# A change to a kernel

A Trainium2 kernel in raw Bass. Each change is traced through the code before it is run; then its result is given, and at the end why.

## The inputs

From the reference program:

~~~python
D_MODEL = 1024
BATCH = 1
SEQ = 512
DEPTH = 2
HEAD_DIM = 64
N_HEADS = D_MODEL // HEAD_DIM
N_MIXERS = 4
GROUP_HEADS = N_HEADS // N_MIXERS
GROUP_WIDTH = GROUP_HEADS * HEAD_DIM
D_FF = 4 * D_MODEL
NORM_EPS = 1e-6
Q_BLOCK = 128
NEG_INF = -1e30
FORCE = 1e30
TINY = 1e-30
N_BUCKETS = 32
MAX_DISTANCE = 128
N_BIAS_HEADS = 3 * GROUP_HEADS
MOBA_BLOCK = 256
MOBA_TOPK = 3
MOBA_Q_CHUNK = 64
NSA_KV_DIM = HEAD_DIM
CMP_LEN = 32
CMP_STRIDE = 16
CMP_HIDDEN = 256
SLC_LEN = 64
SLC_TOPN = 4
WINDOW = 512
DIFF_HALF = HEAD_DIM // 2
SPLIT_SIZES = ((GROUP_WIDTH,) * 3
               + (GROUP_WIDTH,) * 3
               + (GROUP_WIDTH,)
               + (NSA_KV_DIM,) * 6
               + (3 * GROUP_HEADS,)
               + (GROUP_WIDTH,) * 3)
D_IN = sum(SPLIT_SIZES)
D_FF_2 = 2816
D_POOL = 256
POOL_WINDOWS = (2, 4, 8, 16)
POOL_GROUP = D_POOL // len(POOL_WINDOWS)
D_CONV = 256
CONV_WIDTH = 3
NA_HEADS = 8
NA_HEAD_DIM = 64
D_NA = NA_HEADS * NA_HEAD_DIM
def setup_inputs(seed=0):
    out = dict(first_inputs(seed))
    for name, value in second_inputs(seed + 1).items():
        if name != "x":
            out[name + "_2"] = value
    return out
def setup_inputs(seed=0):
    import zlib
    import numpy as np
    out = dict(_drawn_inputs(seed))
    spreads = {}
    factors = {'cmp_pos_k': 23.094,
     'cmp_pos_v': 3.044,
     'diff_lambda': 15.2,
     'pool_scale_2': 3.249,
     'rpb_2': 64.0}
    for name, (base, spread) in spreads.items():
        noise = np.random.default_rng([zlib.crc32(name.encode()), seed]).standard_normal(out[name].shape)
        drawn = base * np.exp(spread * noise) if base else spread * noise
        out[name] = jnp.asarray(drawn.astype(out[name].dtype))
    for name, factor in factors.items():
        out[name] = (out[name] * factor).astype(out[name].dtype)
    return out
~~~

## The kernel

This version passes the check below. Parts that the changes do not touch are left out, as marked.

~~~python
import math
from contextlib import ExitStack
import numpy as np
import concourse.bass as bass
from concourse import mybir
ALU = mybir.AluOpType
ACT = mybir.ActivationFunctionType
AX = mybir.AxisListType
F32 = mybir.dt.float32
F32R = mybir.dt.float32r
P = 128
DEPTH = 2
SEQ = 512
D_MODEL = 1024
NT = SEQ // P
NC = D_MODEL // P
HEAD = 64
HEADS = 4
GROUP = HEADS * HEAD
PAIRS = HEADS // 2
D_FF = 4 * D_MODEL
D_FF2 = 2816
NORM_EPS = 1e-6
LN_EPS = 1e-5
TINY = 1e-30
NEG = -1e30
N_BUCKETS, MAX_DISTANCE = 32, 128
CMP_LEN, CMP_STRIDE, CMP_HIDDEN = 32, 16, 256
N_CMP = (SEQ - CMP_LEN) // CMP_STRIDE + 1
CMP_PAD = 32
SLC_LEN, SLC_TOPN = 64, 4
N_SLC = SEQ // SLC_LEN
DIFF_HALF = HEAD // 2
ALPHA = (2.0 * DEPTH) ** 0.25
POOL_WINDOWS = (2, 4, 8, 16)
GRID_W = 64
GRID_H = SEQ // GRID_W
NA_HEADS, NA_PAIRS = 8, 4
NA_COLS = 16
RPB_W = 2 * NA_COLS - 1
RPB_H = 2 * GRID_H - 1
RPB_PAD = 32
RPB_SIZE = NA_HEADS * GRID_H * RPB_W + 2 * RPB_PAD
NA_TILES = ((0, 2), (0, 3), (1, 3), (2, 2))
NA_KEYS = [n * P for _, n in NA_TILES]
NA_REACH = 3 * NA_COLS
NA_EDGE = 2 * NA_COLS
NA_BIAS = GRID_H * (NA_REACH + 2 * NA_EDGE)
assert GRID_W == NT * NA_COLS and NA_COLS * GRID_H == P
PART = 8
# ... lines 51 to 53 left out
SLOTS = 4
BLOCKS_AT = 12 * SEQ
PIECE = NC * P
R_ATT, R_CMP, R_OUT = 2, 2, NC // SLOTS
R_UP, R_DOWN = PART // SLOTS, NC // SLOTS
ROUND_SB, ROUND_MB, ROUND_DF, ROUND_CMP = 0, R_ATT, 2 * R_ATT, 3 * R_ATT
ROUND_OUT = ROUND_CMP + R_CMP
ROUND_MLP = ROUND_OUT + R_OUT
R_PART1 = R_UP + R_DOWN
ROUNDS1 = ROUND_MLP + PARTS1 * R_PART1
R_GU = [2 * n // SLOTS for n in PARTS2]
ROUNDS_FFN = sum(R_GU) + len(PARTS2) * R_DOWN
ROUND_PROJ = ROUNDS_FFN
ROUND_NA = ROUND_PROJ + 1
# ... lines 68 to 71 left out
GP_SETUP = NC // 2
GP_OUT = 3 * R_ATT * 2
GP_MLP = GP_OUT + NC // 2
GP_PART1 = (PART + NC) // 2
GPS1 = GP_MLP + PARTS1 * GP_PART1
GP_FFN = sum(PARTS2) + len(PARTS2) * NC // 2
GP_PROJ = GP_FFN
GP_NA = GP_PROJ + 2
# ... lines 80 to 87 left out
ST_FINAL = 1 + DEPTH * STAGES1
# ... lines 89 to 91 left out
ST_END = ST_B2 + DEPTH * STAGES2
T5_LOADS = 3 * PAIRS
LAG = 3
STATS = 8
U = 2 * NT
MAPS_MB, MAPS_DF, MAPS_NS = 0, 2 * U, 6 * U
MAPS1 = 10 * U
NORM_MB, NORM_NS = 0, 2 * U
NORMS1 = 6 * U
TR_SB, TR_MB, TR_DF, TR_NS = 0, 2 * U, 4 * U, 6 * U
TRS1 = 10 * U
def columns(**widths):
    at, out = 0, {}
    for name, w in widths.items():
        out[name] = (at, at + w)
        at += w
    return out, at
CONST, CONST_W = columns(ident=P, ones=P, neg_rows=12, head_ones=P, strict=SEQ, cover=N_SLC, past=NT * N_SLC,
# ... lines 110 to 113 left out
def emit(nc, x_in, weights, const_in, bucket_in, par1_in, par2_in, table_in, rpb_in, out):
    with ExitStack() as ctx:
        def sb(name, shape, dtype=F32):
            return ctx.enter_context(nc.sbuf_tensor(name, shape, dtype))
        def sem(name):
            return ctx.enter_context(nc.semaphore(name))
        bias_scratch = nc.dram_tensor("bias_scratch", (12, P, SEQ + P), F32, kind="Internal").ap()
# ... lines 121 to 127 left out
        const = sb("const", [P, CONST_W])
        par1 = sb("par1", [P, PAR1_W])
        par2 = sb("par2", [P, PAR2_W])
        with ExitStack() as hidden_ctx:
            hidH = hidden_ctx.enter_context(nc.sbuf_tensor("hidH", [P, PART, SEQ], F32R))
            hidL = hidden_ctx.enter_context(nc.sbuf_tensor("hidL", [P, PART, SEQ], F32R))
        with ExitStack() as blocks_ctx:
            blocks_ctx.enter_context(nc.sbuf_tensor("below_blocks", [P, BLOCKS_AT], F32))
            blkH = blocks_ctx.enter_context(nc.sbuf_tensor("blkH", [P, CMP_LEN + 1, HEAD], F32R))
            blkL = blocks_ctx.enter_context(nc.sbuf_tensor("blkL", [P, CMP_LEN + 1, HEAD], F32R))
# ... lines 138 to 140 left out
        def c(name):
            return const[:, CONST[name][0]:CONST[name][1]]
        def p1(name):
            return par1[:, PAR1[name][0]:PAR1[name][1]]
        def p2(name):
            return par2[:, PAR2[name][0]:PAR2[name][1]]
        ident, ones = c("ident"), c("ones")
        space = big[:, :].rearrange("p (f s) -> p f s", s=SEQ)
        place = [0]
        def cut(n):
            place[0] += n
            assert place[0] <= 32 * SEQ
            return big[:, place[0] - n:place[0]]
# ... lines 154 to 175 left out
        def flat2(a):
            return a[:, :, :].rearrange("p t d -> p (t d)")
# ... lines 178 to 180 left out
        def sb_unit(bufs, hh, t):
            at = P * t * (t + 1) // 2
            return bufs[hh][:, at:at + (t + 1) * P]
# ... lines 184 to 194 left out
        def bit(n):
            place2[0] += n
            assert place2[0] <= 1024
            return small[:, place2[0] - n:place2[0]]
# ... lines 199 to 220 left out
        def bank(name):
            return ctx.enter_context(nc.psum_tensor(name, [P, SEQ], F32))
        acc = [bank("acc0"), bank("acc1")]
        scp = [bank("score0"), bank("score1")]
        trp = [bank("trans0"), bank("trans1")]
        outp, spare = bank("outp"), bank("spare")
        w_loaded = [sem(f"w_loaded{s}") for s in range(SLOTS)]
        pieces_done = sem("pieces_done")
        evacuated = [sem("evacuated0"), sem("evacuated1")]
        const_rest = sem("const_rest")
        const_loaded, x_loaded, table_loaded = sem("const_loaded"), sem("x_loaded"), sem("table_loaded")
        par_loaded, rpb_loaded = sem("par_loaded"), sem("rpb_loaded")
# ... lines 233 to 258 left out
            sem("ns_turned"), sem("blocks_ready"), sem("hid_copied"), sem("hid_sq"),
            sem("hid_poly"), sem("hid_exp"), sem("gelu_ready"))
        cmp_kv, cmp_copied, cmp_scores, cmp_shift, cmp_exp, pc_ready, pc_turned, pc_copied, imp_ready = (
            sem("cmp_kv"), sem("cmp_copied"), sem("cmp_scores"), sem("cmp_shift"), sem("cmp_exp"),
            sem("pc_ready"), sem("pc_turned"), sem("pc_copied"), sem("imp_ready"))
        gate_exp = sem("gate_exp")
        silu_ready = sem("silu_ready")
        pooled, pool_mm = sem("pooled"), sem("pool_mm")
        out_turned, out_copied = sem("out_turned"), sem("out_copied")
        def big_pad(n, wide):
            return prob[:, :, :].rearrange("p b s -> p (b s)")[:, n * wide:(n + 1) * wide]
        block = ctx.enter_context(nc.Block())
        def settle(eng, *waits):
            waits = [(s, eng.compute_val(value)) for s, value in waits]
            eng.wait_ge(const_loaded, 16)
            for s, value in waits:
                eng.wait_ge(s, value)
        def begin(eng, stage):
            settle(eng, *[(end, stage) for end in (pe_end, act_end, dve_end, pool_end)])
        def finish(eng, end):
            eng.drain().then_inc(end, 1)
        @block.sync
        def _(sp):
            first = CONST["neg_rows"][1]
            sp.dma_start(const[:, 0:first], const_in[:, 0:first]).then_inc(const_loaded, 16)
            sp.dma_start(space[:, 0:2 * NT, :].rearrange("p (t h) s -> p t (h s)", t=NT),
                         x_in.rearrange("(t p) d -> p t d", p=P)).then_inc(x_loaded, 16)
            def piece(offset, width, slot, split):
                if split is not None:
                    sp.wait_ge(split_done, split)
                sp.dma_start(wraw[:, slot, 0:width], bass.AP(weights.tensor, offset, [[width, P], [1, width]])
                             ).then_inc(w_loaded[slot], 16)
            size = P * PIECE
            for s in range(SLOTS):
                piece(s * size, PIECE, s, None)
            sp.dma_start(const[:, first:], const_in[:, first:]).then_inc(const_rest, 16)
            with sp.Fori(1, DEPTH * ROUNDS1) as r:
                for s in range(SLOTS):
                    piece(r * (SLOTS * size) + s * size, PIECE, s, r * SLOTS + s - SLOTS + 1)
            ffn = []
            for n, r_gu in zip(PARTS2, R_GU):
                ffn += [(r_gu, PIECE), (R_DOWN, n * P)]
            runs = ffn + [(1 + NA_PAIRS + R_OUT, PIECE)] + ffn
            layer_size = sum(k * SLOTS * P * w for k, w in runs)
            with sp.Fori(0, DEPTH) as layer:
                at, rounds = DEPTH * ROUNDS1 * SLOTS * size, ROUND_B2
                for k, w in runs:
                    with sp.Fori(0, k) as r:
                        for s in range(SLOTS):
                            piece(layer * layer_size + r * (SLOTS * P * w) + (at + s * P * w), w, s,
                                  layer * (ROUNDS2 * SLOTS) + r * SLOTS + ((rounds - 1) * SLOTS + s + 1))
                    at += k * SLOTS * P * w
                    rounds += k
            for s in range(SLOTS):
                last = DEPTH * (ROUNDS1 * SLOTS * size + layer_size)
                piece(last + s * size, PIECE, s, (ROUND_B2 + DEPTH * ROUNDS2 - 1) * SLOTS + s + 1)
        @block.tensor
        def _(pe):
            def product(slot, rnd, accum, n=NC, hi=opH, lo=opL, ready=None):
                pe.wait_ge(split_done, rnd * SLOTS + slot + 1)
                for k in range(n):
                    if ready is not None:
                        pe.wait_ge(*ready(k))
                    w = slice(k * P, (k + 1) * P)
                    pe.matmul(accum[:, :], wH[:, slot, w], hi[:, k, :], start=k == 0, stop=False)
                    pe.matmul(accum[:, :], wH[:, slot, w], lo[:, k, :], start=False, stop=False)
                    mm = pe.matmul(accum[:, :], wL[:, slot, w], hi[:, k, :], start=False, stop=k == n - 1)
                mm.then_inc(pieces_done, 1)
            def group(j, rnd, gp, n=NC, hi=opH, lo=opL, ready=None):
                pe.wait_ge(evacuated[j % 2], gp + j // 2)
                product(j, rnd, acc[j % 2], n, hi, lo, ready)
            def four(rnd, gp, n=NC, hi=opH, lo=opL, ready=None):
                for j in range(SLOTS):
                    group(j, rnd, gp, n, hi, lo, ready if j == 0 else None)
            def down(rounds, gps, hids, n):
                for r in range(R_DOWN):
                    four(r + rounds, r * 2 + gps, n, hidH, hidL,
                         (lambda k: (hid_ready, hids + k + 1)) if r == 0 else None)
            def op_ready(n):
                return lambda k: ((op_lo, op_lo_pool)[k % 2], n * (NC // 2) + (k // 2 + 1))
            def norm(n):
                settle(pe, (stat_ready, n + 1))
                pe.matmul(scp[0][:, :], ones, stat, start=True, stop=True).then_inc(summed, 1)
                finish(pe, pe_end)
            def layer_norm(n):
                settle(pe, (ln_stat_ready, n + 1))
                pe.matmul(scp[0][:, :], ones, stat, start=True, stop=True).then_inc(ln_summed, 1)
                for k in range(NC):
                    pe.wait_ge(ln_squared, n * NC + k + 1)
                    mm = pe.matmul(scp[1][:, :], ones, squares[:, k, :], start=k == 0, stop=k == NC - 1)
                mm.then_inc(ln_var, 1)
                finish(pe, pe_end)
            def project(it, rnd, gp, ready=None):
                group(0, rnd, gp, ready=ready)
                group(1, rnd, gp)
                pe.wait_ge(qk_ready, it + 1)
                def rest():
                    pe.wait_ge(v_ready, it + 1)
                    for t in range(NT):
                        mm = pe.transpose(spare[:, t * P:(t + 1) * P], vT[:, t * P:(t + 1) * P], ident)
                    mm.then_inc(v_turned, 1)
                    group(3, rnd, gp)
                    pe.wait_ge(v_copied, it + 1)
                return {1: lambda: group(2, rnd, gp), 2: rest}
            def turn_probs(m, width, tb):
                if m >= 2:
                    pe.wait_ge(pt_ready, tb + m - 1)
                for j in range(width // P):
                    mm = pe.transpose(trp[m % 2][:, j * P:(j + 1) * P], m_prob[0][:, j * P:(j + 1) * P], ident)
                mm.then_inc(transposed, 1)
            m_prob = [None]
            def apply_values(m, tb, hh, t, width, values, first=True, last=True, extra=None):
                pe.wait_ge(pt_ready, tb + m + 1)
                o = outp[HEAD * hh:HEAD * (hh + 1), t * P:(t + 1) * P]
                if extra is not None:
                    pe.matmul(o, extra[0], extra[1], start=True, stop=False)
                n = width // P
                for j in range(n):
                    mm = pe.matmul(o, values(j), probT[:, m % 2, j * P:(j + 1) * P],
                                   start=first and extra is None and j == 0, stop=last and j == n - 1)
                mm.then_inc(pv_done, 1)
            def softmax_maps(mb, nb, tb, maps, after={}):
                n = len(maps)
                for i in range(n + LAG + 1):
                    if i < n:
                        q, k, width = maps[i][:3]
                        if i >= 2:
                            pe.wait_ge(biased, mb + i - 1)
                        pe.matmul(scp[i % 2][:, 0:width], q, k, start=True, stop=True).then_inc(scores_ready, 1)
                    turned, applied = i - LAG, i - LAG - 1
                    if 0 <= turned < n:
                        pe.wait_ge(normed, nb + turned + 1)
                        m_prob[0] = prob[:, turned % 4, :]
                        turn_probs(turned, maps[turned][2], tb)
                    if applied >= 0:
                        _, _, width, args = maps[applied]
                        apply_values(applied, tb, width=width, **args)
                    if i in after:
                        after[i]()
            def half_of(a, hh):
                return a[HEAD * hh:HEAD * (hh + 1)]
            def q_tile(hh, t):
                return half_of(qT, hh)[:, t * P:(t + 1) * P]
            def v_head(hh):
                return lambda j: v_nat[:, j, HEAD * hh:HEAD * (hh + 1)]
            def stick_breaking(layer, pair):
                it = layer * 6 + pair
                after = project(it, layer * ROUNDS1 + pair + ROUND_SB, layer * GPS1 + pair * 2 + GP_SETUP,
                                op_ready(layer * SPLITS1))
                ub, tb = layer * (2 * U) + pair * U, layer * TRS1 + pair * U + TR_SB
                units = [(hh, t) for hh in range(2) for t in range(NT)]
                for i, (hh, t) in enumerate(units):
                    if i >= 2:
                        pe.wait_ge(sb_z, ub + i - 1)
                    pe.matmul(scp[i % 2][:, 0:(t + 1) * P], q_tile(hh, t), half_of(kT, hh)[:, 0:(t + 1) * P],
                              start=True, stop=True).then_inc(sb_scores, 1)
                for step in (1, 2):
                    after[step]()
                for i in range(U + 1):
                    if i < U:
                        hh, t = units[i]
                        if t == 0:
                            pe.wait_ge(sb_prob, layer * 4 + pair * 2 + hh + 1)
                        m_prob[0] = sb_unit(sb_t, hh, t)
                        turn_probs(i, (t + 1) * P, tb)
                    if i >= 1:
                        hh, t = units[i - 1]
                        apply_values(i - 1, tb, hh, t, (t + 1) * P, v_head(hh))
                finish(pe, pe_end)
            def moba(layer, pair):
                it = layer * 6 + pair + 2
                after = project(it, layer * ROUNDS1 + pair + ROUND_MB,
                                layer * GPS1 + pair * 2 + (GP_SETUP + 2 * R_ATT))
                softmax_maps(layer * MAPS1 + pair * U + MAPS_MB, layer * NORMS1 + pair * U + NORM_MB,
                             layer * TRS1 + pair * U + TR_MB,
                             [(q_tile(hh, t), half_of(kT, hh)[:, 0:(t + 1) * P], (t + 1) * P,
                               dict(hh=hh, t=t, values=v_head(hh))) for hh in range(2) for t in range(NT)], after)
                finish(pe, pe_end)
            def differential(layer, pair):
# ... lines 438 to 444 left out
                for i in range(U + LAG + 1):
                    if i < U:
                        hh, t = units[i]
                        for half in range(2):
# ... lines 449 to 452 left out
                            pe.matmul(scp[half][:, 0:(t + 1) * P], qT[at:at + DIFF_HALF, t * P:(t + 1) * P],
                                      kT[at:at + DIFF_HALF, 0:(t + 1) * P], start=True, stop=True
                                      ).then_inc(scores_ready, 1)
                    turned, applied = i - LAG, i - LAG - 1
# ... lines 457 to 465 left out
                pe.wait_ge(df_sq, layer * PAIRS + pair + 1)
                pe.matmul(spare[:, :], c("head_ones"), score[:, 0, :], start=True, stop=True).then_inc(df_sum, 1)
                finish(pe, pe_end)
            def nsa_select(layer):
                rnd = layer * ROUNDS1 + ROUND_CMP
                for i, to in ((1, acc[0]), (2, acc[1]), (3, spare)):
                    for t in range(NT):
                        mm = pe.transpose(to[:, t * P:(t + 1) * P], side[:, i, t * P:(t + 1) * P], ident)
                    mm.then_inc(ns_turned, 1)
                pe.wait_ge(blocks_ready, layer + 1)
# ... lines 476 to 489 left out
                settle(pe, (hid_out, layer + 1))
                for h in range(2):
                    mm = pe.transpose(scp[1][:, h * HEAD:(h + 1) * HEAD], rows[0:HEAD, 1, h * P:(h + 1) * P],
                                      ident[0:HEAD, 0:HEAD])
                mm.then_inc(hid_turned, 1)
                pe.wait_ge(gelu_ready, layer * 2 + 2)
                for half in range(2):
                    for h in range(2):
                        pe.matmul(half_of(scp[0], half)[:, 0:N_CMP], p1("w2k")[:, h * HEAD:(h + 1) * HEAD],
                                  gx[:, h, 0:N_CMP], start=h == 0, stop=h == 1)
                for h in range(2):
                    mm = pe.matmul(scp[1][:, 0:HEAD], h1v[:, h, :, :].rearrange("p a b -> p (a b)"),
                                   p1("w2v")[:, h * HEAD:(h + 1) * HEAD], start=h == 0, stop=h == 1)
                mm.then_inc(cmp_kv, 1)
                pe.wait_ge(cmp_copied, layer + 1)
                for t in range(NT):
                    for pair in range(PAIRS):
                        at = (t * PAIRS + pair) * 2 * CMP_PAD
                        mm = pe.matmul(trp[0][:, at:at + 2 * CMP_PAD], side[:, 4 + pair, t * P:(t + 1) * P],
                                       kc_diag[:, :], start=True, stop=True)
                mm.then_inc(cmp_scores, 1)
                for n, src, to in ((0, pc, trp[1]), (1, pcg, trp[0])):
                    pe.wait_ge(pc_ready, layer * 2 + n + 1)
                    for t in range(NT):
                        mm = pe.transpose(to[:, t * P:(t + 1) * P], src[:, t, :, :].rearrange("p a b -> p (a b)"),
                                          ident)
                    mm.then_inc(pc_turned, 1)
                    if n == 0:
                        pe.wait_ge(pc_copied, layer * 2 + 1)
                        for t in range(NT):
                            mm = pe.matmul(scp[0][:, t * N_SLC:(t + 1) * N_SLC], pcT[:, t * P:(t + 1) * P],
                                           c("cover"), start=True, stop=True)
                        mm.then_inc(imp_ready, 1)
                finish(pe, pe_end)
            def nsa_pair(layer, pair):
                pe.wait_ge(pair_ready, layer * PAIRS + pair + 1)
                maps = []
                for hh in range(2):
                    for t in range(NT):
                        cols = slice(0, (t + 1) * P)
                        maps.append((q_tile(hh, t), half_of(side[:, 1, :], hh)[:, cols], (t + 1) * P,
                                     dict(hh=hh, t=t, values=lambda j: vs_nat[:, j, HEAD:2 * HEAD], last=False,
                                          extra=(vc_pair[:, HEAD * hh:HEAD * (hh + 1)],
                                                 pcT[:, t * P:(t + 1) * P]))))
                        maps.append((q_tile(hh, t), half_of(side[:, 2, :], hh)[:, cols], (t + 1) * P,
                                     dict(hh=hh, t=t, values=lambda j: vw_nat[:, j, HEAD:2 * HEAD], first=False)))
                softmax_maps(layer * MAPS1 + pair * (2 * U) + MAPS_NS, layer * NORMS1 + pair * (2 * U) + NORM_NS,
                             layer * TRS1 + pair * (2 * U) + TR_NS, maps)
                finish(pe, pe_end)
            def neighbourhood(layer, pair):
                it = layer * NA_PAIRS + pair + DEPTH * 6
                after = project(it, layer * ROUNDS2 + pair + (ROUND_B2 + ROUND_NA),
                                layer * GPS2 + pair * 2 + (GP_B2 + GP_NA))
                softmax_maps(layer * (4 * U) + pair * U + DEPTH * MAPS1, layer * (4 * U) + pair * U + DEPTH * NORMS1,
                             layer * (4 * U) + pair * U + DEPTH * TRS1,
                             [(q_tile(hh, t), half_of(kT, hh)[:, k0 * P:(k0 + n) * P], n * P,
                               dict(hh=hh, t=t, values=lambda j, hh=hh, k0=k0: v_head(hh)(k0 + j)))
                              for hh in range(2) for t, (k0, n) in enumerate(NA_TILES)], after)
                finish(pe, pe_end)
            def ffn(split, rounds, gps, hids):
                for part, (r_gu, n) in enumerate(zip(R_GU, PARTS2)):
                    with pe.Fori(0, r_gu) as r:
                        four(r + rounds, r * 2 + gps, ready=op_ready(split) if part == 0 else None)
                    down(rounds + r_gu, gps + n, hids, n)
                    rounds, gps, hids = rounds + r_gu + R_DOWN, gps + n + NC // 2, hids + n
                finish(pe, pe_end)
            pe.wait_ge(const_loaded, 16)
            pe.wait_ge(x_loaded, 16)
            for k in range(NC):
                if k >= 2:
                    pe.wait_ge(evacuated[k % 2], k // 2)
                for t in range(NT):
                    at = t * D_MODEL + k * P
                    mm = pe.transpose(acc[k % 2][:, t * P:(t + 1) * P], big[:, at:at + P], ident)
                mm.then_inc(x_turned, 1)
            pe.wait_ge(table_loaded, 32)
            pe.matmul(scp[0][0:12, 0:SEQ], tab33[:, :], bucket[:, 0:SEQ], start=True, stop=True)
            pe.matmul(scp[1][0:12, 0:P], tab33[:, :], bucket[:, SEQ:SEQ + P], start=True, stop=True
                      ).then_inc(vec_ready, 1)
            pe.wait_ge(vec_copied, 1)
            finish(pe, pe_end)
            with pe.Fori(0, DEPTH) as layer:
                stage = layer * STAGES1 + 1
                norm(layer * 2)
                with pe.Fori(0, PAIRS) as pair:
                    stick_breaking(layer, pair)
                with pe.Fori(0, PAIRS) as pair:
                    moba(layer, pair)
                with pe.Fori(0, PAIRS) as pair:
                    differential(layer, pair)
                begin(pe, stage + ST_NSA)
                nsa_select(layer)
                with pe.Fori(0, PAIRS) as pair:
                    begin(pe, stage + pair + ST_NSP)
                    nsa_pair(layer, pair)
                with pe.Fori(0, R_OUT) as r:
                    four(layer * ROUNDS1 + r + ROUND_OUT, layer * GPS1 + r * 2 + (GP_SETUP + GP_OUT),
                         ready=op_ready(layer * SPLITS1 + 1))
                finish(pe, pe_end)
                norm(layer * 2 + 1)
                with pe.Fori(0, PARTS1) as part:
                    rounds = layer * ROUNDS1 + part * R_PART1 + ROUND_MLP
                    gps = layer * GPS1 + part * GP_PART1 + (GP_SETUP + GP_MLP)
                    with pe.Fori(0, R_UP) as r:
                        four(r + rounds, r * 2 + gps, ready=op_ready(layer * SPLITS1 + 2))
                    down(rounds + R_UP, gps + PART // 2, layer * (PARTS1 * PART) + part * PART, PART)
                finish(pe, pe_end)
            norm(2 * DEPTH)
            with pe.Fori(0, DEPTH) as layer:
                stage = layer * STAGES2 + ST_B2
                rounds, gps = layer * ROUNDS2 + ROUND_B2, layer * GPS2 + GP_B2
                hids = layer * (2 * sum(PARTS2)) + DEPTH * PARTS1 * PART
                ffn(layer * SPLITS2 + (SPLIT_B2 - 1), rounds, gps, hids)
                layer_norm(layer * 3)
                four(rounds + ROUND_PROJ, gps + GP_PROJ, ready=op_ready(layer * SPLITS2 + SPLIT_B2))
                finish(pe, pe_end)
                with pe.Fori(0, NA_PAIRS) as pair:
                    neighbourhood(layer, pair)
                begin(pe, stage + ST_POOL)
                for i in range(2):
                    settle(pe, (pooled, layer * 2 + i + 1))
                    for g in range(2):
                        mm = pe.matmul(half_of(scp[i], g)[:, :], half_of(p2("pool_w"), g)[:, i * HEAD:(i + 1) * HEAD],
                                       half_of(side[:, i, :], g), start=True, stop=True)
                    mm.then_inc(pool_mm, 1)
                finish(pe, pe_end)
                with pe.Fori(0, R_OUT) as r:
                    four(rounds + r + ROUND_OUT2, gps + r * 2 + GP_OUT2,
                         ready=op_ready(layer * SPLITS2 + (SPLIT_B2 + 1)))
                finish(pe, pe_end)
                layer_norm(layer * 3 + 1)
                ffn(layer * SPLITS2 + (SPLIT_B2 + 2), rounds + ROUND_FFN2, gps + GP_FFN2, hids + sum(PARTS2))
                layer_norm(layer * 3 + 2)
            begin(pe, ST_END)
            for n in range(2 * NT):
                t, half = n // 2, n % 2
                if n >= 2:
                    pe.wait_ge(out_copied, n - 1)
                for k in range(NC // 2):
                    mm = pe.transpose(acc[n % 2][:, k * P:(k + 1) * P],
                                      xT[:, half * NC // 2 + k, t * P:(t + 1) * P], ident)
                mm.then_inc(out_turned, 1)
        @block.scalar
        def _(act):
            def copy(to, src, scale=1.0):
                return act.activation(to, src, ACT.Copy, scale=scale)
            def power(rs, src, scale, eps, n_ready):
                act.activation(rs, src, ACT.Ln, scale=scale, bias=eps)
                act.drain()
                act.activation(rs, rs, ACT.Exp, scale=-0.5).then_inc(n_ready, 1)
            def op_high(src, k, n=None):
                if n is not None:
                    act.wait_ge(op_raw, n * NC + k + 1)
                copy(opH[:, k, :], src[:, k, :]).then_inc(op_hi, 1)
            def norm(n):
                act.wait_ge(summed, n + 1)
                power(rows[:, 0, :], scp[0][:, :], 1.0 / D_MODEL, eps_norm, rstd_ready)
            def norm_high(n, to):
                for k in range(NC):
                    op_high(to, k, n)
            def layer_norm(n):
                for k in range(NC):
                    act.wait_ge(centred, n * NC + k + 1)
                    act.activation(squares[:, k, :], xT[:, k, :], ACT.Square).then_inc(ln_squared, 1)
                act.wait_ge(ln_var, n + 1)
                power(rows[:, 0, :], scp[1][:, :], 1.0 / D_MODEL, eps_ln, ln_rstd)
            def shift(n, which):
                for k in range(NC):
                    act.wait_ge(ln_scaled, n * NC + k + 1)
                    bias = p2("ln_b")[:, which * NC + k:which * NC + k + 1]
                    act.activation(opH[:, k, :], xT[:, k, :], ACT.Identity, bias=bias)
                    act.activation(xT[:, k, :], xT[:, k, :], ACT.Identity, bias=bias).then_inc(op_hi, 1)
                finish(act, act_end)
            def project(done, scale, to_side, side_scale, it, by_column=False):
                def out_of(j, to, s, order=None):
                    settle(act, (pieces_done, done + j + 1))
                    src = acc[j % 2][:, :]
                    if by_column and order == "tiles":
                        src = src.rearrange("p (r t c) -> p r t c", r=GRID_H, t=NT)
                        to = to.rearrange("p (t r c) -> p r t c", r=GRID_H, t=NT)
                    elif by_column and order == "columns":
                        src = src.rearrange("p (r c) -> p r c", r=GRID_H)
                        to = to.rearrange("p (c r) -> p r c", r=GRID_H)
                    return copy(to, src, s).then_inc(evacuated[j % 2], 1)
                out_of(0, qT, scale, "tiles")
                out_of(1, kT, 1.0, "columns")
                act.drain().then_inc(qk_ready, 1)
                def value():
                    out_of(2, vT, 1.0, "columns")
                    act.drain().then_inc(v_ready, 1)
                def by_token():
                    act.wait_ge(v_turned, it + 1)
                    copy(flat2(v_nat), spare[:, :]).then_inc(v_copied, 1)
                def fourth():
                    out_of(3, side[:, to_side, :].rearrange("p a s -> p (a s)"), side_scale)
                return {1: value, 2: by_token, 3: fourth}
            def probs_out(m, width, tb):
                if m >= 2:
                    act.wait_ge(pv_done, tb + m - 1)
                act.wait_ge(transposed, tb + m + 1)
                copy(probT[:, m % 2, 0:width], trp[m % 2][:, 0:width]).then_inc(pt_ready, 1)
            def softmax_exp(m, width, mb, to):
                act.wait_ge(biased, mb + m + 1)
                act.activation(to[:, 0:width], score[:, m % 2, 0:width], ACT.Exp,
                               bias=negmax[:, m % STATS:m % STATS + 1], scale=-1.0,
                               accum_out=denom[:, m % STATS:m % STATS + 1]).then_inc(exped, 1)
            def softmax_maps(mb, tb, widths, after={}):
                n = len(widths)
                for i in range(n + LAG):
                    if i < n:
                        if i >= 4:
                            act.wait_ge(transposed, tb + i - 3)
                        softmax_exp(i, widths[i], mb, prob[:, i % 4, :])
                    if i >= LAG:
                        probs_out(i - LAG, widths[i - LAG], tb)
                    if i in after:
                        after[i]()
# ... lines 707 to 722 left out
                def weights_of(hh):
                    act.wait_ge(sb_arg, heads + hh + 1)
                    act.activation(sb_t[hh], sb_t[hh], ACT.Exp).then_inc(sb_prob, 1)
# ... lines 726 to 732 left out
            def moba(layer, pair):
                after = project(layer * (ROUNDS1 * SLOTS) + pair * SLOTS + ROUND_MB * SLOTS, HEAD ** -0.5,
                                bass.ds(pair + 2, 1), 1.0, layer * 6 + pair + 2)
                softmax_maps(layer * MAPS1 + pair * U + MAPS_MB, layer * TRS1 + pair * U + TR_MB, causal, after)
                finish(act, act_end)
# ... lines 738 to 758 left out
            def nsa_select(layer):
# ... lines 760 to 788 left out
                act.activation(pc[:, :, :, 0:N_CMP].rearrange("p t h n -> p (t h) n"),
                               pcg[:, :, :, 0:N_CMP].rearrange("p t h n -> p (t h) n"), ACT.Exp
                               ).then_inc(cmp_exp, 1)
                for n, src in enumerate((trp[1], trp[0])):
                    act.wait_ge(pc_turned, layer * 2 + n + 1)
                    if n == 1:
# ... lines 795 to 797 left out
            def nsa_pair(layer, pair):
                softmax_maps(layer * MAPS1 + pair * (2 * U) + MAPS_NS, layer * TRS1 + pair * (2 * U) + TR_NS,
                             [w for w in causal for _ in range(2)])
                finish(act, act_end)
            def neighbourhood(layer, pair):
                after = project(layer * (ROUNDS2 * SLOTS) + pair * SLOTS + (ROUND_B2 + ROUND_NA) * SLOTS, HEAD ** -0.5,
                                bass.ds(pair, 1), 1.0, layer * NA_PAIRS + pair + DEPTH * 6, by_column=True)
                softmax_maps(layer * (4 * U) + pair * U + DEPTH * MAPS1, layer * (4 * U) + pair * U + DEPTH * TRS1,
                             NA_KEYS * 2, after)
                finish(act, act_end)
            def ffn(stage, rounds, count):
                begin(act, stage)
                for r_gu, n in zip(R_GU, PARTS2):
                    with act.Fori(0, r_gu) as r:
                        for j in range(2):
                            settle(act, (pieces_done, r * SLOTS + rounds * SLOTS + 2 * j + 1),
                                   *[(evacuated[1], r * 2 + count)][j:])
                            act.activation(evac[:, j, :], acc[0][:, :], ACT.Silu).then_inc(evacuated[0], 1)
                            act.drain().then_inc(silu_ready, 1)
                    rounds, count = rounds + r_gu + R_DOWN, count + n + NC // 2
                finish(act, act_end)
# ... lines 819 to 831 left out
            def store_bias(head, done):
                act.dma_start(bias_scratch[head:head + HEADS],
                              vec[head:head + HEADS].unsqueeze(1).to_broadcast([HEADS, P, SEQ + P])).then_inc(done, 16)
            def load_t5(to, head, heads):
                act.dma_start(to, bass.AP(bias_scratch.tensor, head * (P * (SEQ + P)) + (P - 1),
                                          [[SEQ + P - 1, P], [P * (SEQ + P), heads], [1, SEQ]])
                              ).then_inc(t5_loaded, 16)
# ... lines 839 to 845 left out
            store_bias(2 * HEADS, bias_stored)
            act.wait_ge(const_rest, 16)
            finish(act, act_end)
            with act.Fori(0, DEPTH) as layer:
# ... lines 850 to 954 left out
        def _(dve):
            def split(rnd, slot):
                dve.wait_ge(w_loaded[slot], rnd * 16 + 32)
                dve.wait_ge(pieces_done, rnd * SLOTS + slot + 1)
                split_piece(slot)
            def split_piece(slot):
                dve.tensor_copy(wH[:, slot, :], wraw[:, slot, :])
                dve.drain()
                dve.tensor_tensor(wL[:, slot, :], wraw[:, slot, :], wH[:, slot, :].bitcast(F32), ALU.subtract
                                  ).then_inc(split_done, 1)
            def split_round(rnd):
                for s in range(SLOTS):
                    split(rnd, s)
            def chunk_low(src, n, k):
                settle(dve, (op_hi, n * NC + k + 1))
                dve.tensor_tensor(opL[:, k, :], src[:, k, :], opH[:, k, :].bitcast(F32), ALU.subtract
                                  ).then_inc(op_lo, 1)
            def op_low(src, n):
                for k in range(0, NC, 2):
                    chunk_low(src, n, k)
            def norm(n, gain, to, at):
                dve.wait_ge(rstd_ready, n + 1)
                for k in range(NC):
                    dve.scalar_tensor_tensor(to[:, k, :], xT[:, k, :], gain[:, k:k + 1], rows[:, 0, :],
                                             ALU.mult, ALU.mult).then_inc(op_raw, 1)
                    if k % 2 == 0 and k > 0:
                        chunk_low(to, at, k - 2)
                chunk_low(to, at, NC - 2)
            def layer_norm(n, which, at):
                dve.wait_ge(ln_summed, n + 1)
                for k in range(NC):
                    dve.scalar_tensor_tensor(xT[:, k, :], scp[0][:, :], -1.0 / D_MODEL, xT[:, k, :],
                                             ALU.mult, ALU.add).then_inc(centred, 1)
                dve.drain()
                dve.wait_ge(ln_rstd, n + 1)
                for k in range(NC):
                    dve.scalar_tensor_tensor(xT[:, k, :], xT[:, k, :],
                                             p2("ln_g")[:, which * NC + k:which * NC + k + 1], rows[:, 0, :],
                                             ALU.mult, ALU.mult).then_inc(ln_scaled, 1)
                    if k % 2 and k > 1:
                        chunk_low(xT, at, k - 3)
                chunk_low(xT, at, NC - 2)
                finish(dve, dve_end)
            def out_chunk(chunk):
                return mixT[:, chunk, :].rearrange("p a s -> p (a s)")
            def bias_map(m, width, mb, bias, selected=None):
                waits = [(scores_ready, mb + m + 1)]
                if m >= 2:
                    waits.append((exped, mb + m - 1))
                if selected is not None:
                    waits.append((sel_ready, selected))
                settle(dve, *waits)
                to, src = score[:, m % 2, 0:width], scp[m % 2][:, 0:width]
                if len(bias.shape) == 3:
                    to, src = (a.rearrange("p (k r) -> p k r", r=GRID_H) for a in (to, src))
                dve.tensor_tensor_reduce(to, src, bias, -1.0, 3e38,
                                         ALU.add, ALU.min, negmax[:, m % STATS:m % STATS + 1]).then_inc(biased, 1)
            def reciprocal_of(m, mb, gate=None):
                col = slice(m % STATS, m % STATS + 1)
                dve.wait_ge(exped, mb + m + 1)
                dve.tensor_scalar(denom[:, col], denom[:, col], TINY, None, ALU.max)
                dve.drain()
                if gate is None:
                    return dve.reciprocal(recip[:, col], denom[:, col])
                dve.reciprocal(recip[:, col], denom[:, col])
                dve.drain()
                return dve.tensor_tensor(recip[:, col], recip[:, col], gate, ALU.mult)
            def splits(rnd):
                split(rnd, 0)
                return {step: lambda step=step: split(rnd, step) for step in (1, 2, 3)}
            def second_third(after):
                return {1: lambda: (after[1](), after[2]()), 3: after[3]}
# ... lines 1027 to 1039 left out
            def heads_out(tb, count, chunk):
                dve.wait_ge(pv_done, tb + count)
                dve.tensor_scalar(out_chunk(chunk), outp[:, :], 1.0, None, ALU.mult)
                finish(dve, dve_end)
            def t5_cols(a, hh, t):
                return a[:, hh, SEQ - (t + 1) * P:SEQ]
            units = [(hh, t) for hh in range(2) for t in range(NT)]
            def t5_wait(eng, layer, n):
                settle(eng, (t5_loaded, layer * (T5_LOADS * 16) + n * 16 + 32))
            def stick_breaking(layer, pair):
# ... lines 1050 to 1053 left out
                for i, (hh, t) in enumerate(units):
                    w = (t + 1) * P
                    dve.wait_ge(sb_scores, ub + i + 1)
                    dve.tensor_tensor(sb_unit(sb_z_buf, hh, t), scp[i % 2][:, 0:w], c("strict")[:, SEQ - w:SEQ], ALU.add
                                      ).then_inc(sb_z, 1)
                dve.drain()
# ... lines 1060 to 1072 left out
            def moba(layer, pair):
                after = second_third(splits(layer * ROUNDS1 + pair + ROUND_MB))
                t5_wait(dve, layer, pair)
                softmax_maps(layer * MAPS1 + pair * U + MAPS_MB,
                             [((t + 1) * P, t5_cols(pair_bias, hh, t), None, None) for hh, t in units], after)
                heads_out(layer * TRS1 + pair * U + TR_MB, U, bass.ds(pair + 2, 1))
# ... lines 1079 to 1112 left out
            def nsa_select(layer):
# ... lines 1114 to 1156 left out
                def flat(a):
                    return a[:, :, :, 0:N_CMP].rearrange("p t h n -> p (t h) n")
                def spread(a):
                    return a.unsqueeze(2).to_broadcast([P, NT * HEADS, N_CMP])
                dve.wait_ge(cmp_scores, layer + 1)
                dve.tensor_tensor(flat(pcg), trp[0][:, :].rearrange("p (a n) -> p a n", n=CMP_PAD)[:, :, 0:N_CMP],
                                  flat(cmp_bias), ALU.add)
                dve.drain()
# ... lines 1165 to 1203 left out
            def gates_of(branch):
                g = gates[:, :, branch * HEADS:(branch + 1) * HEADS]
                return g.unsqueeze(3).to_broadcast([P, NT, HEADS, N_CMP])
# ... lines 1207 to 1236 left out
            def add_tile(rounds, r, j, scale):
                dve.wait_ge(pieces_done, r * SLOTS + rounds * SLOTS + j + 1)
                x = xT[:, bass.ds(r * SLOTS + j, 1), :].rearrange("p a s -> p (a s)")
                if scale is None:
                    ins = dve.tensor_tensor(x, acc[j % 2][:, :], x, ALU.add)
                else:
                    ins = dve.scalar_tensor_tensor(x, x, scale, acc[j % 2][:, :], ALU.mult, ALU.add)
                ins.then_inc(evacuated[j % 2], 1)
            def add_out(rounds, scale=None):
                with dve.Fori(0, R_OUT) as r:
                    for j in range(SLOTS):
                        add_tile(rounds, r, j, scale)
                        split(r + rounds, j)
            def hidden_tile(a, tile):
                return a[:, bass.ds(tile, 1), :].rearrange("p a s -> p (a s)")
            def hidden_low(tile, value):
                dve.tensor_tensor(hidden_tile(hidL, tile), value, hidden_tile(hidH, tile).bitcast(F32), ALU.subtract
                                  ).then_inc(hid_ready, 1)
# ... lines 1255 to 1402 left out
        def _(pool):
# ... lines 1404 to 1416 left out
            def stat_stage(stage, gp, ready, squared):
                begin(pool, stage)
                add_chunks(gp, ready, squared)
                finish(pool, pool_end)
            def out_stage(stage, n, gp, ready, squared):
                begin(pool, stage)
                op_low(mixT, n)
                add_chunks(gp, ready, squared)
                finish(pool, pool_end)
            def idle(stage):
                finish(pool, pool_end)
            causal = [(t + 1) * P for hh in range(2) for t in range(NT)]
            def op_low(src, n):
                for k in range(1, NC, 2):
                    settle(pool, (op_hi, n * NC + k + 1))
                    pool.tensor_tensor(opL[:, k, :], src[:, k, :], opH[:, k, :].bitcast(F32), ALU.subtract
                                       ).then_inc(op_lo_pool, 1)
            def low_stage(stage, src, n):
                begin(pool, stage)
                op_low(src, n)
                finish(pool, pool_end)
# ... lines 1438 to 1470 left out
            with pool.Fori(0, DEPTH) as layer:
# ... lines 1472 to 1484 left out
                    def select(n):
                        hh, t = n // NT, n % NT
                        w = (t + 1) * P
                        if n >= 2:
                            pool.wait_ge(biased, mb + 2 * (n - 2) + 1)
                        pool.tensor_tensor(
                            sel_bias[:, n % 2, 0:w].rearrange("p (j k) -> p j k", k=SLC_LEN),
                            pair_bias[:, hh, SEQ - w:SEQ].rearrange("p (j k) -> p j k", k=SLC_LEN),
                            sel_neg[:, t, 0:w // SLC_LEN].unsqueeze(2).to_broadcast([P, w // SLC_LEN, SLC_LEN]),
                            ALU.add).then_inc(sel_ready, 1)
# ... lines 1495 to 1497 left out
                gps = layer * GPS1 + GP_SETUP
                out_stage(stage + ST_OUT, layer * SPLITS1 + 1, gps + GP_OUT, stat_ready, True)
                low_stage(stage + ST_NORM2, mixT, layer * SPLITS1 + 2)
                stat_stage(stage + ST_MLP, gps + (GPS1 - NC // 2), stat_ready, True)
            low_stage(ST_FINAL, xT, DEPTH * SPLITS1)
            with pool.Fori(0, DEPTH) as layer:
# ... lines 1504 to 1508 left out
                def na_bias(pair):
                    begin(pool, stage + pair + ST_NA)
                    settle(pool, (rpb_loaded, layer * (GRID_H * 16) + GRID_H * 16))
                    for hh in range(2):
                        rel = rpb_raw[:, bass.ds(pair * 2 + hh, 1)].rearrange("p o r k -> p (o r) k")
                        for to, cols, mask in ((first_bias[:, hh], slice(NA_COLS, NA_REACH), "mask_first"),
                                               (inner_bias[:, hh], slice(0, NA_REACH), "mask_inner"),
                                               (last_bias[:, hh], slice(0, NA_EDGE), "mask_last")):
                            pool.tensor_tensor(to, rel[:, :, cols],
                                               c(mask).unsqueeze(1).to_broadcast(list(to.shape)), ALU.add)
                    pool.drain().then_inc(bias_ready, 1)
# ... lines 1520 to 1531 left out
def _bucket(n):
    exact = N_BUCKETS // 2
    nf = np.maximum(n, 1).astype(np.float32)
    large = exact + (np.log(nf / np.float32(exact)) / np.float32(math.log(MAX_DISTANCE / exact))
                     * np.float32(N_BUCKETS - exact)).astype(np.int32)
    return np.where(n < exact, n, np.minimum(large, N_BUCKETS - 1))
def _constants():
    a = np.zeros((P, CONST_W), np.float32)
    def put(name, v):
        lo, hi = CONST[name]
        a[:v.shape[0], lo:hi] = v.reshape(v.shape[0], -1)
    p, m = np.arange(P)[:, None], np.arange(SEQ)[None]
    put("ident", np.eye(P))
    put("ones", np.ones((P, P)))
    put("head_ones", np.kron(np.eye(2), np.ones((HEAD, HEAD))))
    put("strict", np.where(p + SEQ - P - m >= 1, 0.0, NEG))
    start = np.arange(CMP_PAD)[:, None] * CMP_STRIDE
    s0 = np.arange(N_SLC)[None] * SLC_LEN
    cover = np.clip(np.minimum(start + CMP_LEN - 1, s0 + SLC_LEN - 1) - np.maximum(start, s0) + 1, 0, None) / CMP_LEN
    cover[N_CMP:] = 0
    put("cover", np.tile(cover, (HEADS, 1)))
# ... lines 1553 to 1574 left out
    def put(w):
        k = w.shape[0] // P
        out.append(w.reshape(k, P, P).transpose(1, 0, 2).reshape(-1))
# ... lines 1578 to 1582 left out
        def cols(i, pair):
            return w[:, at[i] + pair * P:at[i] + (pair + 1) * P]
# ... lines 1585 to 1605 left out
        def ffn(name):
            f0 = 0
            for n in PARTS2:
                for f in range(f0, f0 + n):
                    for part in ("gate", "up"):
                        put(g[f"{name}_w_{part}_2"][l][:, f * P:(f + 1) * P])
                for d in range(NC):
                    put(g[f"{name}_w_down_2"][l][f0 * P:(f0 + n) * P, d * P:(d + 1) * P])
                f0 += n
# ... lines 1615 to 1629 left out
def _parameters(g):
    a = np.zeros((DEPTH, P, PAR1_W), np.float32)
    b = np.zeros((DEPTH, P, PAR2_W), np.float32)
    def put(to, cols, l, name, v):
        lo, hi = cols[name]
        to[l, :, lo:hi] = v.reshape(P, -1)
    def chunks(v):
        return v.reshape(-1, P).T
    for l in range(DEPTH):
# ... lines 1639 to 1642 left out
        put(a, PAR1, l, "subln", np.tile(g["diff_subln"][l], 2))
        init = 0.8 - 0.6 * math.exp(-0.3 * l)
        put(a, PAR1, l, "lam_init", np.tile(np.array([init, 1.0 - init], np.float32), (P, 1)))
        put(a, PAR1, l, "lam", np.tile(g["diff_lambda"][l].reshape(1, -1), (P, 1)))
# ... lines 1647 to 1654 left out
def kernel(**inputs):
# ... lines 1656 to 1659 left out
    const, bucket = _constants()
# ... lines 1661 to 1674 left out
    args = [nc.dram_tensor(n, a.shape, mybir.dt.from_np(a.dtype), kind="ExternalInput").ap() for n, a in arrays.items()]
    out = nc.dram_tensor("out_x", (SEQ, D_MODEL), F32, kind="ExternalOutput").ap()
# ... lines 1677 to 1680 left out
~~~

## The check

Each version is built for the chip and then run in the instruction-level simulator with its race detector on. The run must end, and the outputs must be finite and agree with the reference within bounds. A version can fail by a data race, a semaphore race, a deadlock, NaN or inf, wrong values, a read of memory that it has not written, or a refusal by the build. The simulator fills memory that was never written with NaN and refuses most reads of bytes that still belong to an earlier tile.

## Change 1, to the kernel above

~~~diff
--- before.py
+++ after.py
@@ -336,17 +336,25 @@
                          (lambda k: (hid_ready, hids + k + 1)) if r == 0 else None)
             def op_ready(n):
                 return lambda k: ((op_lo, op_lo_pool)[k % 2], n * (NC // 2) + (k // 2 + 1))
+            def stay_busy(n):
+                for _ in range(n):
+                    pe.matmul(trp[0][:, :], ident, c("strict"), start=True, stop=True)
             def norm(n):
+                stay_busy(4)
                 settle(pe, (stat_ready, n + 1))
                 pe.matmul(scp[0][:, :], ones, stat, start=True, stop=True).then_inc(summed, 1)
+                stay_busy(6)
                 finish(pe, pe_end)
             def layer_norm(n):
+                stay_busy(3)
                 settle(pe, (ln_stat_ready, n + 1))
                 pe.matmul(scp[0][:, :], ones, stat, start=True, stop=True).then_inc(ln_summed, 1)
+                stay_busy(2)
                 for k in range(NC):
                     pe.wait_ge(ln_squared, n * NC + k + 1)
                     mm = pe.matmul(scp[1][:, :], ones, squares[:, k, :], start=k == 0, stop=k == NC - 1)
                 mm.then_inc(ln_var, 1)
+                stay_busy(6)
                 finish(pe, pe_end)
             def project(it, rnd, gp, ready=None):
                 group(0, rnd, gp, ready=ready)
~~~

### Trace

1. Diff, in order.
 - New helper `stay_busy(n)`: PE matmuls into all of `trp[0]`, stationary `ident`, moving `c("strict")`, no semaphore.
 - `norm`: 4 before `settle`, 6 after the `summed` matmul and before `finish`.
 - `layer_norm`: 3 before `settle`, 2 after `ln_summed`, 6 after `ln_var`.

2. Legality. `ident` is [128,128] F32 and `strict` is SEQ=512 columns of F32. The output is [128,512] F32, 2048 bytes, exactly one bank. K is 128 on both sides. `start=True, stop=True` overwrites, so nothing accumulates from older bits. The operands are legal, and no memory is added.

3. Counts. The added matmuls increment nothing. `summed`, `ln_summed`, `ln_var` and `pe_end` keep their increments per call: `summed` still reaches n+1 from the real matmul. The added instructions contain no wait, so no new cycle can form.

4. Does a filler overwrite `trp[0]` while ACT still reads it? Its regular reader is `copy(probT[:, m % 2, 0:width], trp[m % 2][:, 0:width]).then_inc(pt_ready, 1)`. For `neighbourhood` with n=8, PE runs i from 0 to 11; i=4 applies map 0, i=11 applies map 7, each after `pe.wait_ge(pt_ready, tb + m + 1)`. The last wait is for tb+8, so every copy is finished before PE leaves the stage. `moba` and `nsa_pair` use the same function, and `stick_breaking` applies its last unit after the same wait.

5. `nsa_select` also uses `trp[0]`: scores read by DVE, then the transpose of `pcg` read by ACT on `pc_turned` n=1. The next PE stage has `begin(pe, stage + pair + ST_NSP)`, which waits for the act, dve and pool ends of the preceding stage. Those reads are closed well before `norm(layer*2+1)`.

6. Does a filler clobber something PE itself needs later? In `norm`, the result sits in `scp[0]`. In `layer_norm`, the variance group sits in `scp[1]`, and the two middle fillers run before its k=0. Their zero region is the bank of `trp[0]` alone, so neither result's bits are cleared. Later transposes into `trp[0]` come from PE too, and the Trainium skill states that matmuls start and complete in program order.

7. Who writes `strict`, and does PE wait for it? In `columns`, `ident` is 0:128, `ones` 128:256, `neg_rows` 256:268, `head_ones` 268:396, `strict` 396:908. The sync queue has `first = CONST["neg_rows"][1]`, so first=268. `const[:, 0:first]` increments `const_loaded`; columns 268 onwards come from `sp.dma_start(const[:, first:], const_in[:, first:]).then_inc(const_rest, 16)`, issued after the x load and four weight pieces. The two halves have separate semaphores, so `const_loaded` says nothing about `strict`.

8. PE's path to the first filler: waits on `const_loaded` 16, `x_loaded` 16, `evacuated` up to 3, `table_loaded` 32, `vec_copied` 1, then `finish(pe, pe_end)`. Trip 0 of the layer loop enters `norm(0)` and issues four matmuls reading columns 396:908 before `settle(pe, (stat_ready, n + 1))`. No printed wait there names `const_rest`.

9. Could `vec_copied` carry `const_rest` transitively? On ACT, the printed order is `store_bias(2 * HEADS, bias_stored)`, then `act.wait_ge(const_rest, 16)`, then `finish(act, act_end)`. The vector copies must precede that store of them, hence precede that wait. The lines making `vec_copied` and the early DVE lines are left out, but the printed placement puts ACT's acquisition after it. The x load and `const_rest` DMA share a queue, yet the Trainium skill's DMA page says completion there is not FIFO, and the latter was issued later anyway.

10. Later calls. From `norm(1)` on, `begin(pool, stage)` before the statistics takes `act_end`, which follows the `const_rest` wait, and `stat_ready` passes this to PE. So the six trailing fillers of `norm(1)` and all later ones are ordered. At least the first four are exposed, on trip 0.

11. Weighing. The four leading matmuls of `norm(0)` read SBUF bytes that an unordered DMA writes. If the DMA is late in time, they also read never-written bytes, though the product in `trp[0]` is overwritten by later transposes before use, so final values should survive. The missing order exists on every schedule; the unwritten read depends on timing. The forecast is a data race between the `const_rest` DMA and PE's read of `strict`.

Verdict before the run: it fails with a data race (chance of passing: 6 in 100).

### Result

The version failed with a data race.

~~~text
RaceCondition: Single-core race (core 0)
READ(const) without proper synchronization with prior op WRITE(const) that updates const_rest to 16, but this READ only waited on const_rest >= 0. The prior op is SDMA packets on HWDGE queue of SP (qSPDynamicHW) engines 0,1,2,3,4,5,6,7,8,9,10,11,12,13,14,15 (#6 on engine 0).
Prior Instruction I-58 :  SP DMACopy out=[dt.float32@const_set+268:[[2180, 128], [1, 1912]]] in=[dt.float32@in_const_set+268:[[2180, 128], [1, 1912]]] queue=qSPDynamicHW mode=Copy oob_is_err=True cce_op=AluOpType.bypass single_packet=False ant_dge_precooked=True  update:S[const_rest]+=16
Current Instruction I-828 :  PE Matmult out=[dt.float32@trans0_set:[[512, 128], [1, 512]]] in=[dt.float32@const_set+396:[[2180, 128], [1, 512]], dt.float32@const_set:[[2180, 128], [1, 128]]] start_tensor_calc=True stop_tensor_calc=True tile_size=(128, 128) tile_position=(0, 0) 
~~~

## Trying a fix

Steps 7 and 8 already name this fault. I-58 is the second constant load from column 268, updating const_rest to 16; I-828 is a leading filler reading const+396, `strict`, into trans0 with const_rest >= 0. PE needs its own wait before the layer loop.

~~~diff
--- before.py
+++ after.py
@@ -576,4 +576,5 @@
                       ).then_inc(vec_ready, 1)
             pe.wait_ge(vec_copied, 1)
+            pe.wait_ge(const_rest, 16)
             finish(pe, pe_end)
             with pe.Fori(0, DEPTH) as layer:
~~~

One wait for const_rest 16, placed before every `norm` and `layer_norm`, orders all filler reads of `strict` after the load. The semaphore rises once, and its DMA is issued after four weight pieces that wait for nothing on PE, so no cycle forms. All fillers stay. What remains is a second race that this one hid, on trans0 with a reader in a left-out line; the printed stage ends make that unlikely. Chance of passing: 92 in 100.

The patched version passed the check.

The pass confirms that the wait orders the filler reads of `strict` and that no other race or deadlock stood behind the first in the simulator; the patched version was not run on a chip. The patch cures the fault and keeps every filler. PE's setup `finish` now also waits for the load, so the leading fillers of `norm(0)` cannot overlap it, though ACT's `finish` already waited. The wait could also follow PE's setup `finish`.

## Why change 1 failed

The deciding rule comes from the DMA page of the Trainium skill: a DMA's own full semaphore count shows that its data has landed, and `const_loaded` counts another DMA, issued earlier.

Before the change, PE's first printed read past column 268 was `c("head_ones")` in `differential`, after many cross-engine waits. The printed `act.wait_ge(const_rest, 16)` before ACT's `finish` is the likely carrier.

On a chip the order is missing too, but the filler product in `trp[0]` has no printed reader before being overwritten, and the read cannot alter `const`. The outputs would therefore likely be unharmed (not run).

The trace in hindsight. The forecast was right, and by the real cause. Steps 7 and 8 decided it: their column sums agree with the offsets in the message, and no printed PE wait named `const_rest`. Step 9's ordering of the vector copies, and step 10's claim that `stat_ready` passes `act_end` on, rest partly on left-out lines. The result settles step 9's doubt, since the checker found no wait on `const_rest` reaching PE. That the fillers from `norm(1)` on were already ordered is not separately tested, because the patched version makes PE wait before all of them. Its pass supports steps 4 to 6 on `trp[0]` in the simulator.

To carry over. When filler matmuls borrow a constant that is loaded by several DMAs, work out the columns they read and find, on that engine before the first filler, a wait that carries the semaphore of the DMA writing those columns.
